# A change to a kernel

A Trainium2 kernel in Tile. Each change is traced through the code before it is run; then its result is given, and at the end why.

## The inputs

From the reference program:

~~~python
D_MODEL = 1024
BATCH = 1
SEQ = 512
DEPTH = 1
HEAD_DIM = 64
N_HEADS = 8
N_KV_HEADS = 2
GROUP = N_HEADS // N_KV_HEADS
WINDOW = 128
BLOCK = 128
ATTN_SCALE = HEAD_DIM ** -0.5
ATTN_WIDTH = N_HEADS * HEAD_DIM
KV_WIDTH = N_KV_HEADS * HEAD_DIM
CONV_GROUPS = 8
CONV_WIDTH = CONV_GROUPS * 64
CONV_K = 3
IN_WIDTH = ATTN_WIDTH + 2 * KV_WIDTH + 3 * CONV_WIDTH + 2 * D_MODEL
D_FF = 2816
FFN_CONV_K = 3
NORM_EPS = 1e-5
HEAD_DIM_2 = D_MODEL // 16
NSA_HEADS = 6
NSA_KV_GROUPS = 2
NSA_HPG = NSA_HEADS // NSA_KV_GROUPS
CMP_BLOCK = 32
CMP_STRIDE = 16
CMP_HIDDEN = 2 * HEAD_DIM_2
SLC_BLOCK = 64
SLC_TOPN = 16
WINDOW_2 = 512
NSA_QBLOCK = 64
FORCE_BONUS = 1000.0
NEG_BIG = -1e30
LB_FLOOR = 1e-30
SB_HEADS = 4
SB_QBLOCK = 128
HG_HEADS = 6
HG_KDIM = HEAD_DIM_2
HG_VDIM = HEAD_DIM_2
HG_CHUNK = 64
NUM_BUCKETS = 32
MAX_DISTANCE = 128
D_NSA = NSA_HEADS * HEAD_DIM_2
D_KV = NSA_KV_GROUPS * HEAD_DIM_2
D_SB = SB_HEADS * HEAD_DIM_2
D_HG = HG_HEADS * HG_VDIM
LN_EPS = 1e-5
def setup_inputs(seed=0):
    out = dict(first_inputs(seed))
    for name, value in second_inputs(seed + 1).items():
        if name != "x":
            out[name + "_2"] = value
    return out
def setup_inputs(seed=0):
    import zlib
    import numpy as np
    out = dict(_drawn_inputs(seed))
    spreads = {}
    factors = {'sinks': 8.0,
     'ffn_norm': 3.853,
     'cmp_pos_2': 8.0,
     'w_ck1_2': 5.496,
     'w_ck2_2': 5.618,
     'hg_norm_w_2': 5.923,
     'ln_b_2': 2.667,
     'rel_bias_2': 5.353}
    for name, (base, spread) in spreads.items():
        noise = np.random.default_rng([zlib.crc32(name.encode()), seed]).standard_normal(out[name].shape)
        drawn = base * np.exp(spread * noise) if base else spread * noise
        out[name] = jnp.asarray(drawn.astype(out[name].dtype))
    for name, factor in factors.items():
        out[name] = (out[name] * factor).astype(out[name].dtype)
    return out
~~~

## The kernel

This version passes the check below. Parts that the changes do not touch are left out, as marked.

~~~python
import math
from contextlib import ExitStack
import numpy as np
import concourse.bass as bass
import concourse.tile as tile
from concourse import mybir
from concourse._compat import with_exitstack
F32 = mybir.dt.float32
F32R = mybir.dt.float32r
BF16 = mybir.dt.bfloat16
U8 = mybir.dt.uint8
AF = mybir.ActivationFunctionType
ALU = mybir.AluOpType
AX = mybir.AxisListType
P = 128
T = 512
D = 1024
KT = 8
NEG = -1e30
ALPHA = 2.0 ** 0.25
NFF = 22
SM = {}
_off = 0
for _n, _w in (
    ("mix", 8), ("ffn", 8), ("fin", 8), ("bin", 34), ("cw", 12), ("fcw", 132),
    ("sink", 8), ("pos", 32), ("hgn", 3), ("lb", 3),
):
    SM[_n] = (_off, _w)
    _off += _w
SMW = _off
CM = {}
_off = 0
for _n, _w in (
    ("ident", 128), ("bones", 128), ("ntri", 128), ("m8", 128),
    ("band", 256), ("valid", 1),
):
    CM[_n] = (_off, _w)
    _off += _w
CMW = _off
IN2 = {}
for _n, _c in (("nq", 3), ("kc", 0), ("vc", 0), ("ks", 0), ("vs", 0), ("kw", 0), ("vw", 0), ("bq", 2), ("bk", 2),
               ("bv", 2), ("gq", 3), ("gf", 3), ("gi", 3), ("z", 8)):
    for _i in range(max(_c, 1)):
        IN2[(_n, _i) if _c else _n] = len(IN2)
WARM = 10
RATE_A = [0.593, 0.587, 0.591, 0.741, 0.778]
RATE_B = [0.318, 0.367, 0.286, 0.332, 0.497]
ORDER = [('gf', 0), ('gq', 0), 'kc', ('gi', 0), 'ng', 'vc', ('nq', 0), ('gf', 1), ('gq', 1), ('nq', 2), 'kw', 'ks', 'vs', ('bq', 0), ('gi', 1), ('gf', 2), 'vw', ('bk', 0), ('nq', 1), ('bv', 0), ('gq', 2), ('gi', 2), ('bq', 1), ('bk', 1), ('bv', 1)]
SEQ = [('g', 0), ('g', 1), ('b', 0), ('g', 2), ('b', 1)]
KORD = [6, 5, 7, 0, 3, 1, 4, 2]
ORDER += [("z", _c) for _c in KORD]
@with_exitstack
def tile_net(ctx, tc, a, out):
    nc = tc.nc
    V, A, G, TE = nc.vector, nc.scalar, nc.gpsimd, nc.tensor
    PSUM = bass.MemoryType.PSUM
    cp = ctx.enter_context(tc.tile_pool(name="cp", bufs=1))
    wp = ctx.enter_context(tc.tile_pool(name="wp", bufs=2))
    xp = ctx.enter_context(tc.tile_pool(name="xp", bufs=16))
    hp = ctx.enter_context(tc.tile_pool(name="hp", bufs=1))
    qp = ctx.enter_context(tc.tile_pool(name="qp", bufs=8))
    dp = ctx.enter_context(tc.tile_pool(name="dp", bufs=1, space=bass.MemoryType.DRAM))
    pm = ctx.enter_context(tc.tile_pool(name="pm", bufs=1, space=PSUM))
    count = [0]
    def nm(s):
        count[0] += 1
        return f"{s}{count[0]}"
    SLOTS = {"r": 8, "np": 20, "gp": 8, "hk": 8, "lv": 6, "bi": 6, "nk": 8, "dk": 4}
    def tl(tag, d=F32):
        return hp.tile([P, T], d, tag=tag, name=nm(tag), bufs=SLOTS[tag])
    def xt(d=F32R):
        return xp.tile([P, T], d, tag="x", name=nm("x"))
    def rt(d=F32):
        return tl("r", d)
    turn = [0]
    def wk(d=F32):
        turn[0] += 1
        return tl("dk" if turn[0] % 3 == 0 else "nk", d)
    def of(tag):
        return lambda d=F32: tl(tag, d)
    def small(w):
        return qp.tile([P, w], F32, tag=f"q{w}", name=nm("q"), bufs={6: 1, 8: 4, 20: 4, 32: 2, 192: 2, 64: 5}.get(w, 6))
    PB = {"m": 2, "ga": 2, "gb": 2, "oa": 1, "ob": 1}
    def bank(tag):
        return pm.tile([P, T], F32, tag=tag, name=nm("p" + tag), bufs=PB[tag])
    def stt(o, i0, s, i1, op0, op1):
        V.scalar_tensor_tensor(o, i0, s, i1, op0, op1)
    def tt(o, i0, i1, op):
        V.tensor_tensor(o, i0, i1, op)
    def mm(o, l, r, start=True, stop=True):
        return TE.matmul(o, l, r, start=start, stop=stop)
    def run(products, after=()):
        with tc.high_priority(offset=1000):
            for p in products:
                i = p().ins
                for z in after:
                    tc.add_manual_dep(i, z.ins.name, mybir.DependencyInfo(
                        mybir.DependencyClass.Sync, mybir.DependencyReason.DATA), reason="run")
    def later(*a):
        return lambda: mm(*a)
    done = set()
    act6 = []
    def need(*keys):
        while not all(k in done for k in keys):
            yield None
    def paced(g, rate):
        for c in g:
            yield c if c is None else c / rate
    def drive(*tasks):
        live = [[0.0, rate, g] for g, rate in tasks]
        while live:
            for t in sorted(live, key=lambda z: z[0]):
                try:
                    c = next(t[2])
                except StopIteration:
                    live.remove(t)
                    break
                if c is not None:
                    t[0] += c / t[1]
                    break
            else:
                raise RuntimeError("nothing can go on")
    def raw_tile():
        return wp.tile([P, 8, P], F32, tag="raw", name=nm("raw"), bufs=2)
    def fetch(src, nk, w=P):
        raw = raw_tile()[:, :nk, :w]
        nc.sync.dma_start(raw, src)
        return raw
    def split_w(raw, cuts=(0, 8)):
        nk, w = raw.shape[1], raw.shape[2]
        wh = wp.tile([P, 8, P], F32R, tag="wh", name=nm("wh"), bufs=2)[:, :nk, :w]
        wl = wp.tile([P, 8, P], F32R, tag="wl", name=nm("wl"), bufs=2)[:, :nk, :w]
        with tc.high_priority(offset=100):
            for c0, c1 in zip(cuts, cuts[1:]):
                c = slice(c0, min(c1, nk))
                A.copy(wh[:, c], raw[:, c])
                tt(wl[:, c], raw[:, c], wh[:, c].bitcast(F32), ALU.subtract)
        return wh, wl
    class Weights:
        def __init__(self, srcs):
            self.srcs, self.raw, self.w, self.n = srcs, [], [], 0
        def ahead(self, loads, splits):
            while len(self.raw) < min(loads, len(self.srcs)):
                self.raw.append(fetch(*self.srcs[len(self.raw)]))
            while len(self.w) < min(splits, len(self.raw)):
                self.w.append(split_w(self.raw[len(self.w)]))
        def take(self):
            n = self.n
            self.n += 1
            self.ahead(n + 4, n + 2)
            return self.w[n]
    def dense(ws, xs, use, pre=None, tag="m", rows=P, hold=None):
        ps = bank(tag)[:rows]
        k, c = 0, 0
        while k < len(xs):
            wh, wl = ws.take()
            for n in range(wh.shape[1]):
                xh, xl = xs[k]
                mm(ps, wh[:, n], xh, k == 0, False)
                mm(ps, wh[:, n], xl, False, False)
                mm(ps, wl[:, n], xh, False, k == len(xs) - 1)
                k += 1
                c += 1
                if c == 2:
                    c = 0
                    yield 1.3
        if hold is not None and pre is None:
            hold.append((use, ps))
        else:
            if pre:
                pre()
            for u, p in hold or ():
                u(p)
            use(ps)
        yield 0.65 * c
    def alt(n):
        return ("m", "oa", "m", "ob")[n % 4]
    def split(src, scale=None, new=None):
        h, l = new(F32R), new(F32R)
        if scale is None:
            A.copy(h, src)
            tt(l, src, h.bitcast(F32), ALU.subtract)
        else:
            A.activation(h, src, AF.Copy, scale=scale)
            stt(l, src, scale, h.bitcast(F32), ALU.mult, ALU.subtract)
        return h, l
    def last_act():
        return next(i for i in reversed(nc.cur_bb.bb.instructions) if i.engine == mybir.EngineType.Activation)
    def act_set(name):
        tc.keep_in_program_order(A.preload_act_table_set(name))
    def rsqrt(ms, dst, wk=wk):
        y = wk()
        if not act6:
            act_set("natural_log_exp_and_others")
        A.activation(y, ms, AF.Ln)
        A.activation(y, y, AF.Exp, scale=-0.5)
        t = wk()
        tt(t, y, y, ALU.mult)
        tt(t, t, ms, ALU.mult)
        V.tensor_scalar(t, t, -0.5, 1.5, ALU.mult, ALU.add)
        tt(dst, y, t, ALU.mult)
    def rms_scale(sq, dst):
        ps = bank("gb")
        for n, s in enumerate(sq):
            mm(ps, ones, s, n == 0, n == len(sq) - 1)
        ms = wk()
        V.tensor_scalar(ms, ps, 1.0 / D, 1e-5, ALU.mult, ALU.add)
        rsqrt(ms, dst)
    class Squares:
        def __init__(self):
            self.acc = None
        def add(self, src):
            s = wk()
            A.activation(s, src, AF.Square)
            if self.acc is None:
                self.acc = s
            else:
                G.tensor_tensor(self.acc, self.acc, s, ALU.add)
    def rs_tile(n):
        return cp.tile([P, T], F32, tag="rs", name=n, bufs=1)
    smt = cp.tile([P, SMW], F32, tag="smt", name="smt")
    nc.sync.dma_start(smt, a["small"])
    W1 = Weights([(a["w_in"][n], 8) for n in range(34)])
    raw = raw_tile()
    W1.raw.append(raw)
    xin = []
    cuts = (0, 2, 4, 8)
    for k in range(KT):
        t = tl("np")
        nc.sync.dma_start(t, a["xT"][k])
        xin.append(t)
        if k < 3:
            c = slice(cuts[k], cuts[k + 1])
            nc.sync.dma_start(raw[:, c], a["w_in"][0, :, c])
        elif k == 5:
            W1.ahead(2, 0)
    W1.ahead(3, 0)
    cst = cp.tile([P, CMW], F32, tag="cst", name="cst")
    nc.sync.dma_start(cst, a["const"])
    def S(n, i=0, w=None):
        o, full = SM[n]
        return smt[:, o + i:o + i + (full if w is None else w)]
    def C(n):
        o, w = CM[n]
        return cst[:, o:o + w]
    ident = C("ident")
    def const_col(v):
        t = cp.tile([P, 1], F32, tag=nm("cc"), name=nm("cc"))
        G.memset(t, v)
        return t
    one = const_col(1.0)
    eps = const_col(1e-5 / (ALPHA * ALPHA))
    ones = cp.tile([P, P], F32, tag="ones", name="ones")
    G.memset(ones, 1.0)
    warm = bank("gb")
    for _ in range(WARM):
        mm(warm[:, 0:P], ones, ones)
    W1.w.append(split_w(raw, cuts))
    xs = [split(xin[k], S("mix", k, 1), xt) for k in range(KT)]
    sq = []
    with tc.issue_after(last_act()):
        for k in range(KT):
            s = wk()
# ... lines 264 to 275 left out
    def scaled(ps, r, dst=None):
        t = wk() if dst is None else dst
        tt(t, ps, r, ALU.mult)
        return t
    bh = cp.tile([P, 34], F32, tag="bh", name="bh")
    V.tensor_scalar(bh, S("bin"), 0.5, None, ALU.mult)
    b8 = cp.tile([P, 4], F32, tag="b8", name="b8")
    V.tensor_scalar(b8, S("bin", 0, 4), 0.125, None, ALU.mult)
    def to_nat(src, dst, tag="ga"):
        ps = bank(tag)
        for i in range(4):
            TE.transpose(ps[:, i * P:(i + 1) * P], src[:, i * P:(i + 1) * P], ident)
        A.copy(dst, ps)
    def split_q(t, new):
        q = [new(F32R), new(F32R)]
        for g in range(2):
            h, o = slice(64 * g, 64 * g + 64), slice(64 - 64 * g, 128 - 64 * g)
            A.copy(q[g][h], t[h])
            tt(q[g][o], t[h], q[g][h].bitcast(F32), ALU.subtract)
        return q
    def split_k(t, new, newl=None):
        k, low = [new(F32R), new(F32R)], [(newl or new)(F32R) for _ in range(2)]
        for g in range(2):
            h, o = slice(64 * g, 64 * g + 64), slice(64 - 64 * g, 128 - 64 * g)
            A.copy(k[g][h], t[h])
            A.copy(k[g][o], t[h])
            for x in (h, o):
                tt(low[g][x], t[h], k[g][h].bitcast(F32), ALU.subtract)
        return k, low
    def scores(o, q, k, g, qc, kc):
        mm(o, q[g][:, qc], k[0][g][:, kc], True, False)
        mm(o, q[g][:, qc], k[1][g][:, kc], False, True)
# ... lines 308 to 312 left out
    def use_in(n):
        def use(ps):
# ... lines 315 to 318 left out
            elif n == 4:
                t = scaled(ps, rstd1)
                A.activation(t, t, AF.Identity, bias=S("bin", 4, 1))
                kv1["k"] = split_k(t, of("hk"))
            elif n == 5:
                t = scaled(ps, rstd1)
                A.activation(t, t, AF.Identity, bias=S("bin", 5, 1))
                to_nat(t, vn)
            elif n < 18:
# ... lines 328 to 332 left out
                elif c == 1:
                    A.activation(t, t, AF.Identity, bias=b)
                    u = wk()
                    stt(u, cur["cc"], S("bin", n - 1, 1), t, ALU.add, ALU.mult)
                    y = wk()
                    A.activation(y, u, AF.Copy, scale=S("cw", 3 * j + 2, 1))
                    stt(y[:, 1:], u[:, :T - 1], S("cw", 3 * j + 1, 1), y[:, 1:], ALU.mult, ALU.add)
                    stt(y[:, 2:], u[:, :T - 2], S("cw", 3 * j, 1), y[:, 2:], ALU.mult, ALU.add)
                    cur["y"] = y
                else:
                    stt(t, t, b, cur["y"], ALU.add, ALU.mult)
                    conv[j] = split(t, None, of("np"))
            else:
                j = n - 18
                t = scaled(ps, rstd1)
                g = tl("bi" if j < 6 else "lv" if j < 12 else "hk" if j < 15 else "np")
                A.activation(g, t, AF.Tanh, bias=bh[:, n:n + 1], scale=0.5)
                gates[j] = g
            done.add(("in", n))
        return use
    def in_proj():
        hold = []
        for n in range(34):
            yield from dense(W1, xs, use_in(n), (lambda: rms_scale(sq[:1], rstd1)) if n == 1 else None,
                             alt(n) if n < 4 else "m", hold=hold if n < 2 else None)
    def softmax_a(j, ip):
        ss = [bank(t) for t in ("ga", "gb")]
        lo = [P if ip == 0 and u == 0 else 0 for u in range(2)]
        for u in range(2):
            i = 2 * ip + u
            for hh in range(2):
                scores(ss[hh][:, u * 256 + lo[u]:u * 256 + 256], qT[j], kv1["k"], hh,
                       slice(i * P, (i + 1) * P), slice((i - 1) * P + lo[u], (i + 1) * P))
        st = small(20)
        sbs = [wk(), wk()]
        for hh in range(2):
            sk = S("sink", j + 4 * hh, 1)
            for u in range(2):
                c = slice(u * 256 + lo[u], u * 256 + 256)
                n = 2 * hh + u
                V.tensor_tensor_reduce(
                    sbs[hh][:, c], ss[hh][:, c], C("band")[:, lo[u]:], 1.0, sk, ALU.add, ALU.max, st[:, n:n + 1]
                )
        V.tensor_scalar(st[:, 4:8], st[:, 0:4], -1.0, None, ALU.mult)
        for n in range(4):
            hh, u = divmod(n, 2)
            c = slice(u * 256 + lo[u], u * 256 + 256)
            A.activation(sbs[hh][:, c], sbs[hh][:, c], AF.Exp, bias=st[:, 4 + n:5 + n], accum_out=st[:, 8 + n:9 + n])
        for hh in range(2):
            A.activation(
                st[:, 12 + 2 * hh:14 + 2 * hh], st[:, 4 + 2 * hh:6 + 2 * hh], AF.Exp, bias=S("sink", j + 4 * hh, 1)
            )
        tt(st[:, 8:12], st[:, 8:12], st[:, 12:16], ALU.add)
        V.reciprocal(st[:, 16:20], st[:, 8:12])
        for n in range(4):
            hh, u = divmod(n, 2)
            c = slice(u * 256 + lo[u], u * 256 + 256)
            V.tensor_scalar(sbs[hh][:, c], sbs[hh][:, c], st[:, 16 + n:17 + n], None, ALU.mult)
        return sbs, lo
    def softmax_b(j, ip, po, sbs, lo):
        pts, ends = [], []
        for hh in range(2):
            ps = bank("ga" if hh == 0 else "gb")
            for u in range(2):
                for b in range(lo[u] // P, 2):
                    c = slice((2 * u + b) * P, (2 * u + b + 1) * P)
                    TE.transpose(ps[:, c], sbs[hh][:, c], ident)
            pT = wk()
            c = slice(lo[0], T)
            ends.append(V.tensor_copy(pT[:, c], ps[:, c]) if hh == 0 else A.copy(pT[:, c], ps[:, c]))
            pts.append(pT)
        yield 1.0
        todo = []
        for u in range(2):
            i = 2 * ip + u
            bs = list(range(lo[u] // P, 2))
            for b in bs:
                sblk = i + b - 1
# ... lines 411 to 457 left out
    def use_out(e):
        def use(ps):
            xr = wk()
            nc.sync.dma_start(xr, a["xT"][e])
            hs[e] = rt()
            tt(hs[e], ps, xr, ALU.add)
            hn[e] = split(hs[e], S("ffn", e, 1), xt)
            sqs.add(hs[e])
        return use
# ... lines 467 to 472 left out
        f, half = divmod(n, 2)
# ... lines 474 to 490 left out
    d1 = dp.tile([6, 1024], F32, tag="d1", name="d1")
    d2 = dp.tile([6, 128, 1024], F32, tag="d2", name="d2")
# ... lines 493 to 495 left out
        oh = wk()
        nc.sync.dma_start(oh[0:33], a["onehot"][:, 512 * i:512 * i + 512])
        ps = bank("ga")
# ... lines 499 to 507 left out
    x2 = [None] * 8
    sqs = Squares()
    Wd = Weights([(a["w_down"][e, :, k0:k0 + n], n) for e in range(8) for k0, n in ((0, 8), (8, 8), (16, 6))])
    def use_down(e):
        def use(ps):
            tt(hs[e], ps, hs[e], ALU.add)
            x2[e] = split(hs[e], S("fin", e, 1), xt)
            sqs.add(hs[e])
        return use
    for e in range(8):
        drive((dense(Wd, hid, use_down(e), tag=alt(e)), 1.0))
    rstd3 = rs_tile("rs3")
    rcol = cp.tile([P, 4], F32, tag="rcol", name="rcol")
    lbs = cp.tile([P, 24], F32, tag="lbs", name="lbs")
    L = S("lb")
    def lower_bounds():
        tt(lbs[:, 0:3], L, L, ALU.subtract)
        tc.keep_in_program_order(A.activation(lbs[:, 0:3], lbs[:, 0:3], AF.Exp))
        V.reciprocal(lbs[:, 3:6], lbs[:, 0:3])
        tt(lbs[:, 3:6], lbs[:, 0:3], lbs[:, 3:6], ALU.mult)
        tt(lbs[:, 6:9], lbs[:, 3:6], lbs[:, 3:6], ALU.subtract)
        V.tensor_scalar(lbs[:, 9:12], lbs[:, 6:9], 1e-30, 2.0 ** 50, ALU.max, ALU.mult)
        A.activation(lbs[:, 9:12], lbs[:, 9:12], AF.Ln)
        V.tensor_scalar(lbs[:, 9:12], lbs[:, 9:12], -50.0 * math.log(2.0), None, ALU.add)
        V.tensor_scalar(lbs[:, 12:15], lbs[:, 6:9], -1.0, 1.0, ALU.mult, ALU.add)
        A.activation(lbs[:, 15:18], lbs[:, 12:15], AF.Ln)
        tt(lbs[:, 18:21], lbs[:, 15:18], lbs[:, 9:12], ALU.subtract)
    def norm3():
        act_set("natural_log_exp_and_others")
        act6.append(1)
        rms_scale([sqs.acc], rstd3)
        lower_bounds()
    W2 = Weights([(a["w_gate"], 8, 18) if key == "ng" else (a["w_in_2"][IN2[key]], 8) for key in ORDER])
    cmi = cp.tile([P, 3, P], U8, tag="cmi", name="cmi")
    cmf = tl("nk")[:, 0:384]
    nc.sync.dma_start(cmf, a["cmask"])
    G.tensor_copy(cmi, cmf.rearrange("p (m t) -> p m t", m=3))
    pr = {}
    mixed = [None] * 8
    outs = [None] * 8
    rmask = cp.tile([P, T], BF16, tag="rmask", name="rmask")
    G.memset(rmask, 1.0)
    G.memset(rmask.rearrange("p (n w) -> p n w", w=64)[:, :, 0:1], 0.0)
    trir = cp.tile([P, 3, P], F32R, tag="trir", name="trir")
    A.copy(trir[:, 0], C("ntri"))
    A.activation(trir[:, 1], ones, AF.Copy, scale=-1.0)
    A.copy(trir[:, 2], ident)
    dk, hk, nk = of("dk"), of("hk"), of("nk")
    def pairs(t):
        return t.rearrange("p (n w) -> p n w", w=2)
    def forget(c, f):
        la, l1, dl = (lbs[:, o + c:o + c + 1] for o in (9, 15, 18))
        e = dk()
        A.activation(e, f, AF.Abs)
        A.activation(e, e, AF.Exp, scale=-1.0)
        A.activation(e, e, AF.Ln, bias=one)
        stt(e, f, 0.0, e, ALU.min, ALU.subtract)
        k = tl("gp")
        tt(k, e, f, ALU.subtract)
        A.activation(k, k, AF.Exp, bias=l1)
        mx = dk()
        V.tensor_scalar(mx, e, l1, la, ALU.add, ALU.max)
        A.activation(e, e, AF.Abs, bias=dl)
        A.activation(e, e, AF.Exp, scale=-1.0)
        A.activation(e, e, AF.Ln, bias=one)
        tt(mx, mx, e, ALU.add)
        b = tl("gp")
        V.tensor_tensor_scan(b, rmask, mx, 0.0, ALU.mult, ALU.add)
        pr["gk", c], pr["gb", c] = k, b
    def nearest(c, v):
        k, q, b = pr["gk", c], pr["gq", c], pr["gb", c]
        s0, s1 = dk(), dk()
        tt(s0, q, k, ALU.mult)
        u, w = s1[:, 0:256], s1[:, 256:512]
        tt(u, pairs(b)[:, :, 1], pairs(b)[:, :, 0], ALU.subtract)
        A.activation(u, u, AF.Exp)
        tt(u, u, pairs(q)[:, :, 1], ALU.mult)
        tt(u, u, pairs(k)[:, :, 0], ALU.mult)
        p0, p1 = bank("ga"), bank("ga")
        mm(p0, C("bones"), s0)
        mm(p1[:, 0:256], C("bones"), u)
        o = rt()
        tt(o, p0, v, ALU.mult)
        tt(w, p1[:, 0:256], pairs(v)[:, :, 0], ALU.mult)
        tt(pairs(o)[:, :, 1], pairs(o)[:, :, 1], w, ALU.add)
        pr["go", c] = o
    gate = cp.tile([P, 4, 18], F32, tag="gate", name="gate")
    def gates2(ps):
        t = dk()[0:18]
        stt(t, ps, -1.0, rstd3[0:18], ALU.mult, ALU.mult)
        V.tensor_scalar(t, t, 80.0, None, ALU.min)
        gps = bank("gb")
        for i in range(4):
            TE.transpose(gps[:, 18 * i:18 * i + 18], t[:, i * P:(i + 1) * P], ident[0:18, 0:18])
        A.activation(gate.rearrange("p i h -> p (i h)"), gps[:, 0:72], AF.Exp)
        V.tensor_scalar(gate, gate, 1.0, None, ALU.add)
        V.reciprocal(gate, gate)
        g0 = gate[:, 0].rearrange("p (h b) -> p h b", b=3)[:, :, 0]
        V.tensor_scalar(g0, g0, C("valid"), None, ALU.mult)
    def use2(key):
        kind, c = (key, None) if isinstance(key, str) else key
        def use(ps):
            if kind == "gf":
                forget(c, scaled(ps, rstd3, dk()))
            elif kind == "gq":
                pr[key] = scaled(ps, rstd3, tl("gp"))
            elif kind == "gi":
                v = scaled(ps, rstd3, dk())
                t = tl("gp")
                to_nat(v, t)
                pr[key] = t
                nearest(c, v)
            elif kind in ("vs", "vw", "bv"):
                t = tl("gp" if kind == "bv" else "np")
                to_nat(scaled(ps, rstd3, dk()), t, "ga" if kind == "bv" else "gb")
                pr[key] = t
            elif kind in ("kc", "vc"):
                pr[key] = scaled(ps, rstd3, nk())
            elif kind == "nq":
                t = dk()
                stt(t, ps, 0.125, rstd3, ALU.mult, ALU.mult)
                pr[key] = split_q(t, of("np"))
            elif kind in ("ks", "kw"):
                pr[key] = split_k(scaled(ps, rstd3, dk()), of("np"))
            elif kind == "bq":
                t = dk()
                stt(t, ps, 0.125, rstd3, ALU.mult, ALU.mult)
                pr[key] = split_q(t, of("gp"))
            elif kind == "bk":
                pr[key] = split_k(scaled(ps, rstd3, dk()), of("np"), of("r"))
            elif kind == "ng":
                gates2(ps)
            else:
                z = scaled(ps, rstd3, dk())
                th = dk() if outs[c] else tl("gp")
                A.activation(th, z, AF.Abs)
                A.activation(th, th, AF.Exp, scale=-1.0)
                A.activation(th, th, AF.Ln, bias=one)
                stt(th, z, 0.0, th, ALU.min, ALU.subtract)
                A.activation(th, th, AF.Exp)
                tt(th, th, z, ALU.mult)
                pr[key] = th
            done.add(key)
        return use
    def finish(n):
        th, o = pr["z", n], outs[n]
        tt(th, th, o, ALU.mult)
        mixed[n] = split(th, 1.0 / ALPHA, of("lv") if n > 4 else of("bi") if n < 3 else of("gp"))
    def token_scale():
        ps = bank("gb")
        for i in range(4):
            mm(ps[:, 2 * i:2 * i + 2], rstd3[0:1, i * P:(i + 1) * P], ones[0:1, 0:2])
        V.tensor_copy(rcol, ps[:, 0:8].rearrange("p (i c) -> p i c", c=2)[:, :, 0])
    def in_proj2():
        for n, key in enumerate(ORDER):
            yield from dense(W2, x2, use2(key), norm3 if n == 0 else None,
                             "m" if n > 3 else alt(n), 18 if key == "ng" else P)
            if n == 4:
                token_scale()
        done.add("proj")
    def finishing(ns):
        for n in ns:
            while outs[n] is None or ("z", n) not in done:
                yield None
            finish(n)
            yield 0
    bias = []
    def load_bias():
        for h in range(6):
            t = tl("bi")
            nc.sync.dma_start(
                t, bass.AP(tensor=d2a.tensor, offset=d2a.offset + h * 128 * 1024 + 127, ap=[[1023, 128], [1, 512]])
            )
            bias.append(t)
    biasc = []
    def load_biasc():
        for i in range(4):
            if i % 2 == 0:
                t = tl("np")
                G.memset(t, NEG)
            v = t[:, 256 * (i % 2):256 * (i % 2) + 186].rearrange("p (h n) -> p h n", h=6)
            biasc.append(v)
            for h in range(6):
                n = 31 - 8 * (3 - i)
                o = 31 + 128 * (3 - i)
                G.tensor_copy(v[:, h, 0:n], bias[h][:, o:o + 16 * (n - 1) + 1:16])
    def compress(name, w1name, w2name):
        w1 = [nk().rearrange("p (k h) -> p k h", k=4) for _ in range(4)]
        for n in range(4):
            nc.sync.dma_start(w1[n], a[w1name][:, 4 * n:4 * n + 4])
        w2 = small(64)
        nc.sync.dma_start(w2, a[w2name])
        yield from need(name)
        src = pr[name]
        blks = [nk(), nk()]
        pos = S("pos").rearrange("p (r j) -> p r j", r=2)
        for n in range(2):
            blk = blks[n][:, 0:496].rearrange("p (j n) -> p j n", j=8)
            for g in range(2):
                s = src[64 * g:64 * g + 64]
                for par in range(2):
                    v = bass.AP(tensor=s.tensor, offset=s.offset + par + 16 * n,
                                ap=[list(s.ap[0]), [2, 8], [16, 31]])
                    V.tensor_tensor(
# ... lines 712 to 714 left out
        yield 0
        ps = bank("gb")
        for k in range(16):
            mm(ps[:, 0:62], w1[k // 4][:, k % 4], blks[k // 8][:, 62 * (k % 8):62 * (k % 8) + 62], k == 0, k == 15)
# ... lines 719 to 730 left out
    kcT = cp.tile([P, 2, 32], F32, tag="kcT", name="kcT")
    vcn = [cp.tile([P, 2, 64], F32, tag=f"vcn{h}", name=f"vcn{h}") for h in range(3)]
# ... lines 733 to 739 left out
        ps = bank("gb")
# ... lines 741 to 747 left out
        ps = bank("gb")
# ... lines 749 to 785 left out
        st = small(16)
# ... lines 787 to 850 left out
    ZP = [(0, 0), (1, 0), (2, 0), (1, 384)]
    ZW = [512, 512, 256]
    def strict(t, o):
        return G.affine_select(t[:, o:o + P], t[:, o:o + P], [[1, P]], ALU.is_gt, 0.0, base=0, channel_multiplier=-1)
# ... lines 855 to 921 left out
    def recurrence(cs):
        for c in cs:
            yield from need(("gf", c), ("gq", c), ("gi", c))
            yield from recurrence_pair(c, pr["gq", c], pr["gk", c], pr["gb", c], pr["gi", c])
    def recurrence_pair(c, q, k, b, vn_):
        def level(m):
            nb = T // (2 * m)
            def view(t):
                return t.rearrange("p (n w) -> p n w", w=2 * m)
            d = hk()
            tt(view(d), view(b), view(b)[:, :, m - 1:m].to_broadcast([P, nb, 2 * m]), ALU.subtract)
            A.activation(view(d)[:, :, :m], view(d)[:, :, :m], AF.Exp, scale=-1.0)
            A.activation(view(d)[:, :, m:], view(d)[:, :, m:], AF.Exp)
            kq = tl("lv")
            tt(view(kq)[:, :, :m], view(d)[:, :, :m], view(k)[:, :, :m], ALU.mult)
            tt(view(kq)[:, :, m:], view(d)[:, :, m:], view(q)[:, :, m:], ALU.mult)
            return kq
        def ch(t):
            return t.rearrange("p (n w) -> p n w", w=64)
        R = [slice(0, 64), slice(64, 128)]
# ... lines 942 to 944 left out
        A.activation(d, d, AF.Exp, scale=-1.0)
# ... lines 946 to 963 left out
        for hh in range(2):
# ... lines 965 to 983 left out
        def v4(t):
            return t.rearrange("p (a n w) -> p a n w", a=2, w=64)
# ... lines 986 to 1003 left out
        for hh in range(2):
            y1.append(hk())
            A.copy(y1[hh], x1[hh])
        yield 1.8
        t2 = hk()
        x1 = [bank("ga"), bank("ga")]
        run([later(x1[hh][:, P * n:P * n + P], kq128[R[hh], 256 * n:256 * n + P], kq128[R[hh], 256 * n + P:256 * n + 256])
             for n in range(2) for hh in range(2)])
        ends = []
        for hh in range(2):
            y2.append(t2[:, 256 * hh:256 * hh + 256])
            ends.append(A.copy(y2[hh], x1[hh][:, 0:256]))
        yield 1.0
        po = bank("oa")
        todo = []
        for i in range(4):
            parts = []
            for hh in range(2):
# ... lines 1022 to 1027 left out
                ][i])
            for n in range(len(parts[0])):
                for hh in range(2):
                    J, rhs = parts[hh][n]
                    todo.append(later(po[R[hh], i * P:(i + 1) * P], vn_[:, J * P + 64 * hh:J * P + 64 * hh + 64], rhs,
                                      n == 0, n == len(parts[0]) - 1))
        run(todo, ends)
        yield 2.5
        o = pr["go", c]
        tt(o, po, o, ALU.add)
        s = hk()
        A.activation(s, o, AF.Square)
        ps = bank("ga")
        mm(ps, C("bones"), s)
        ms = hk()
        V.tensor_scalar(ms, ps, 1.0 / 64, 1e-6, ALU.mult, ALU.add)
        rr = hk()
        rsqrt(ms, rr, hk)
        stt(o, o, S("hgn", c, 1), rr, ALU.mult, ALU.mult)
        outs[5 + c] = o
        yield 0.9
    def stream_a():
        for (kind, c), r in zip(SEQ, RATE_A):
            yield from paced((recurrence if kind == "g" else sticks)([c]), r)
    load_bias()
    drive((in_proj2(), 1.0), (stream_a(), 1.0), (sparse(), 1.0), (finishing(KORD), 1.0))
    wo = {}
    def load_out(half):
        for n, k in enumerate(KORD):
            rv = raw_tile()[:, 0:4].rearrange("p a b -> p (a b)")
            nc.sync.dma_start(rv, a["w_out_2"][half, k])
            wo[half, k] = split(rv, None, of("np") if half == 0 else xt if n < 6 else of("hk"))
    load_out(0)
    x2t = [[None] * 2 for _ in range(4)]
    for half in range(2):
        ps = [bank(t) for t in (("ga", "ga", "oa", "ob"), ("m", "m", "gb", "gb"))[half]]
        for k in range(4):
            h, l = x2[4 * half + k]
            for i in range(4):
                mm(ps[i][:, k * P:(k + 1) * P], h[:, i * P:(i + 1) * P], trir[:, 2], True, False)
                mm(ps[i][:, k * P:(k + 1) * P], l[:, i * P:(i + 1) * P], trir[:, 2], False, True)
        for i in range(4):
            x2t[i][half] = nk()
            with tc.high_priority(offset=100):
                A.activation(x2t[i][half], ps[i], AF.Copy, scale=rcol[:, i:i + 1])
    load_out(1)
    lng, lnb = (raw_tile().rearrange("p a b -> p (a b)") for _ in range(2))
    nc.sync.dma_start(lng, a["ln_g"].to_broadcast([P, D]))
    nc.sync.dma_start(lnb, a["ln_b"].to_broadcast([P, D]))
    bns = [small(20) for _ in range(4)]
    seen = [0] * 4
    def product(ps, n, half, i, c=slice(0, T)):
        mh, ml = (z[:, i * P:(i + 1) * P] for z in mixed[KORD[n]])
        wh, wl = (z[:, c] for z in wo[half, KORD[n]])
        mm(ps, mh, wh, n == 0, False)
        mm(ps, ml, wh, False, False)
        mm(ps, mh, wl, False, n == 7)
    def add(ps, half, i, c=slice(0, T)):
        y = x2t[i][half][:, c]
        tt(y, ps, y, ALU.add)
        V.bn_stats(bns[i][:, seen[i]:seen[i] + 6], y)
        seen[i] += 6
    po = [bank(t) for t in ("ga", "ga", "oa", "ob")]
    for n in range(KT):
        for i in range(4):
            product(po[i], n, 0, i)
    for i in range(4):
        add(po[i], 0, i)
    for i in range(4):
        for c, t in ((slice(0, T), alt(i)),) if i < 3 else ((slice(0, 256), "ob"), (slice(256, T), "gb")):
            ps = bank(t)[:, 0:c.stop - c.start]
            for n in range(KT):
                product(ps, n, 1, i, c)
            add(ps, 1, i, c)
        ag = small(8)
        V.bn_aggr(ag[:, 0:2], bns[i][:, 0:seen[i]])
        A.activation(ag[:, 3:4], ag[:, 1:2], AF.Ln, bias=eps)
        A.activation(ag[:, 3:4], ag[:, 3:4], AF.Exp, scale=-0.5)
        V.tensor_scalar(ag[:, 2:3], ag[:, 1:2], 1e-5 / (ALPHA * ALPHA), None, ALU.add)
        stt(ag[:, 4:5], ag[:, 3:4], ag[:, 2:3], ag[:, 3:4], ALU.mult, ALU.mult)
        V.tensor_scalar(ag[:, 4:5], ag[:, 4:5], -0.5, 1.5, ALU.mult, ALU.add)
        tt(ag[:, 3:4], ag[:, 3:4], ag[:, 4:5], ALU.mult)
        for hf in range(2):
            y = x2t[i][hf]
            stt(y, y, ag[:, 0:1], lng[:, T * hf:T * hf + T], ALU.subtract, ALU.mult)
            stt(y, y, ag[:, 3:4], lnb[:, T * hf:T * hf + T], ALU.mult, ALU.add)
            nc.sync.dma_start(out[i * P:(i + 1) * P, T * hf:T * hf + T], y)
def _bucket(rel):
    n = np.maximum(rel, 0)
    large = 16 + (np.log(np.maximum(n, 1).astype(np.float32) / np.float32(16))
                  / np.float32(math.log(8.0)) * np.float32(16)).astype(np.int32)
    return np.where(n < 16, n, np.clip(large, 0, 31))
def _constants():
    f = np.float32
    p = np.arange(P)
    lt = p[:, None] < p[None, :]
    c = {}
    c["ident"] = np.eye(P, dtype=f)
    c["bones"] = (p[:, None] // 64 == p[None, :] // 64).astype(f)
    c["ntri"] = -(p[:, None] >= p[None, :]).astype(f)
    c["m8"] = (lt & (p[:, None] // 8 != p[None, :] // 8)).astype(f)
    k = np.arange(256)
    band = (k[None] > p[:, None]) & (k[None] <= p[:, None] + P)
    c["band"] = np.where(band, 0.0, NEG).astype(f)
    c["valid"] = (p >= 31).astype(f)[:, None]
    const = np.concatenate([c[n] for n in CM], axis=1)
    ms = []
    for m in (4, 2, 16):
        ms.append((p[:, None] // (2 * m) == p[None] // (2 * m)) & (p[:, None] % (2 * m) < m) & (p[None] % (2 * m) >= m))
    cmi = np.concatenate(ms, axis=1).astype(f)
    rel = 511 - np.arange(1024)
    b = _bucket(rel)
    oh = np.zeros((33, 1024), f)
    ok = rel >= 0
    oh[b[ok], np.nonzero(ok)[0]] += 1.0
    oh[31, ok] -= 1.0
    oh[32, ~ok] = 1.0
    return np.ascontiguousarray(const), cmi, oh
def _cols(v):
    return v.reshape(-1, P).T
def _blocks(w):
    k, n = w.shape
    return w.reshape(k // P, P, n // P, P).transpose(2, 1, 0, 3)
def _layout(i):
    pair = lambda step: np.concatenate([np.r_[64 * j:64 * j + 64, 64 * (j + step):64 * (j + step) + 64] for j in range(step)])
    q1 = pair(4)
    cin = [q1, 512 + np.arange(256)]
    for j in range(4):
        for base in (1280, 1792, 768):
            cin.append(base + P * j + np.arange(P))
    for j in range(8):
        for base in (2304, 3328):
            cin.append(base + P * j + np.arange(P))
    cin = np.concatenate(cin)
    q2 = pair(3)
    off = np.cumsum([0, 384, 128, 128, 128, 128, 128, 128, 18, 384, 256, 256, 256, 256, 384, 384, 384, 384])
    nq, kc, vc, ks, vs, kw, vw, ng, nz, bq, bk, bv, bz, gq, gf, gi, gz = off[:-1]
    r = np.arange
    cin2 = np.concatenate([
        nq + q2, kc + r(128), vc + r(128), ks + r(128), vs + r(128), kw + r(128), vw + r(128),
        bq + r(256), bk + r(256), bv + r(256), gq + r(384), gf + r(384), gi + r(384),
        nz + q2, bz + r(256), gz + r(384),
    ])
    rmix = np.concatenate([q2, r(384, 1024)])
    f = np.float32
    w_in, w_in2 = i["w_in"][0], i["w_in_2"][0]
    const, cmi, oh = _constants()
    pos = i["cmp_pos_2"][0].reshape(16, 2, 64).transpose(2, 1, 0).reshape(64, 32)
    small = {
        "mix": _cols(i["mix_norm"][0]), "ffn": _cols(i["ffn_norm"][0]), "fin": _cols(i["final_norm"]),
        "bin": _cols(i["b_in"][0][cin]),
        "cw": i["conv_w"][0].reshape(3, 4, P).transpose(2, 1, 0).reshape(P, 12),
        "fcw": i["ffn_conv_w"][0].reshape(3, 44, P).transpose(2, 1, 0).reshape(P, 132),
        "sink": np.broadcast_to(i["sinks"][0], (P, 8)),
        "pos": np.concatenate([pos, pos], axis=0),
        "hgn": _cols(i["hg_norm_w_2"][0]), "lb": _cols(i["hg_lb_2"][0]),
    }
    up = _blocks(i["w_up"][0])
    br = np.concatenate([_blocks(i["w_attn_branch"][0][q1]), _blocks(i["w_conv_branch"][0])], axis=2)
    wo2 = i["w_out_2"][0][rmix]
    return {
        "xT": i["x"][0].T.reshape(KT, P, T),
        "small": np.concatenate([small[n] for n in SM], axis=1),
        "const": const, "cmask": cmi, "onehot": oh,
        "tbl": np.concatenate([i["rel_bias_2"], np.full((1, 6), NEG, f)], axis=0),
        "w_in": _blocks(w_in[:, cin]),
        "w_br": br,
        "w_out": _blocks(i["w_out"][0]),
        "w_up": np.stack([up[:NFF], up[NFF:]], axis=1).reshape(2 * NFF, P, KT, P),
        "w_down": _blocks(i["w_down"][0]),
        "w_in_2": _blocks(w_in2[:, cin2]),
        "w_gate": w_in2[:, ng:ng + 18].reshape(KT, P, 18).transpose(1, 0, 2),
        "w_ck1": i["w_ck1_2"][0].reshape(16, P, P).transpose(1, 0, 2), "w_ck2": i["w_ck2_2"][0],
        "w_cv1": i["w_cv1_2"][0].reshape(16, P, P).transpose(1, 0, 2), "w_cv2": i["w_cv2_2"][0],
        "w_out_2": wo2.reshape(KT, P, 2, T).transpose(2, 0, 1, 3),
        "ln_g": i["ln_g_2"], "ln_b": i["ln_b_2"],
    }
def kernel(**inputs):
    import concourse.bacc as _bacc
    from concourse.bass_utils import run_bass_kernel_spmd as _run
    nc = _bacc.Bacc("TRN2", target_bir_lowering=False, num_devices=1)
    arrays, aps = {}, {}
    for name, v in _layout({k: np.asarray(v) for k, v in inputs.items()}).items():
        v = np.ascontiguousarray(v)
        arrays[f"in_{name}"] = v
        aps[name] = nc.dram_tensor(f"in_{name}", v.shape, mybir.dt.from_np(v.dtype), kind="ExternalInput").ap()
    out = nc.dram_tensor("out_0_dram", (T, D), F32, kind="ExternalOutput").ap()
    with tile.TileContext(nc) as tc:
        tile_net(tc, aps, out)
    r = _run(nc, [arrays], core_ids=[0])
    return r.results[0]["out_0_dram"].reshape(1, T, D)
~~~

## The check

Each version is built for the chip and then run in the instruction-level simulator with its race detector on. The run must end, and the outputs must be finite and agree with the reference within bounds. A version can fail by a data race, a semaphore race, a deadlock, NaN or inf, wrong values, a read of memory that it has not written, or a refusal by the build. The simulator fills memory that was never written with NaN and refuses most reads of bytes that still belong to an earlier tile. Tile gives a tile its slot at its first write; tiles of one tag take their slots in the order in which the code first writes them, while other ready work may be reordered; a deadlock over slots is found when the kernel is built.

## Change 1, to the kernel above

~~~diff
--- before.py
+++ after.py
@@ -32,7 +32,7 @@
 _off = 0
 for _n, _w in (
     ("ident", 128), ("bones", 128), ("ntri", 128), ("m8", 128),
-    ("band", 256), ("valid", 1),
+    ("sel", 18), ("valid", 1),
 ):
     CM[_n] = (_off, _w)
     _off += _w
@@ -123,11 +123,21 @@
     def raw_tile():
         return wp.tile([P, 8, P], F32, tag="raw", name=nm("raw"), bufs=2)
     def fetch(src, nk, w=P):
-        raw = raw_tile()[:, :nk, :w]
-        nc.sync.dma_start(raw, src)
+        raw = raw_tile()[:, :nk]
+        if w < P:
+            G.memset(raw[:, :, w:], 0.0)
+            packed.append(raw)
+        nc.sync.dma_start(raw[:, :, 0:w], src)
         return raw
+    packed = []
     def split_w(raw, cuts=(0, 8)):
         nk, w = raw.shape[1], raw.shape[2]
+        if any(raw is x for x in packed):
+            both = wp.tile([P, 8, P], F32R, tag="wh", name=nm("wh"), bufs=2)
+            with tc.high_priority(offset=100):
+                A.copy(both, raw)
+                tt(both[:, :, 32:50], raw[:, :, 0:18], both[:, :, 0:18].bitcast(F32), ALU.subtract)
+            return both, None
         wh = wp.tile([P, 8, P], F32R, tag="wh", name=nm("wh"), bufs=2)[:, :nk, :w]
         wl = wp.tile([P, 8, P], F32R, tag="wl", name=nm("wl"), bufs=2)[:, :nk, :w]
         with tc.high_priority(offset=100):
@@ -157,8 +167,9 @@
             for n in range(wh.shape[1]):
                 xh, xl = xs[k]
                 mm(ps, wh[:, n], xh, k == 0, False)
-                mm(ps, wh[:, n], xl, False, False)
-                mm(ps, wl[:, n], xh, False, k == len(xs) - 1)
+                mm(ps, wh[:, n], xl, False, wl is None and k == len(xs) - 1)
+                if wl is not None:
+                    mm(ps, wl[:, n], xh, False, k == len(xs) - 1)
                 k += 1
                 c += 1
                 if c == 2:
@@ -237,6 +248,8 @@
     W1.ahead(3, 0)
     cst = cp.tile([P, CMW], F32, tag="cst", name="cst")
     nc.sync.dma_start(cst, a["const"])
+    band = tl("np")[:, 0:256]
+    nc.sync.dma_start(band, a["band"])
     def S(n, i=0, w=None):
         o, full = SM[n]
         return smt[:, o + i:o + i + (full if w is None else w)]
@@ -371,7 +384,7 @@
                 c = slice(u * 256 + lo[u], u * 256 + 256)
                 n = 2 * hh + u
                 V.tensor_tensor_reduce(
-                    sbs[hh][:, c], ss[hh][:, c], C("band")[:, lo[u]:], 1.0, sk, ALU.add, ALU.max, st[:, n:n + 1]
+                    sbs[hh][:, c], ss[hh][:, c], band[:, lo[u]:], 1.0, sk, ALU.add, ALU.max, st[:, n:n + 1]
                 )
         V.tensor_scalar(st[:, 4:8], st[:, 0:4], -1.0, None, ALU.mult)
         for n in range(4):
@@ -593,13 +606,14 @@
         pr["go", c] = o
     gate = cp.tile([P, 4, 18], F32, tag="gate", name="gate")
     def gates2(ps):
-        t = dk()[0:18]
-        stt(t, ps, -1.0, rstd3[0:18], ALU.mult, ALU.mult)
-        V.tensor_scalar(t, t, 80.0, None, ALU.min)
+        t = dk()
+        stt(t, ps, -1.0, rstd3, ALU.mult, ALU.mult)
         gps = bank("gb")
         for i in range(4):
-            TE.transpose(gps[:, 18 * i:18 * i + 18], t[:, i * P:(i + 1) * P], ident[0:18, 0:18])
-        A.activation(gate.rearrange("p i h -> p (i h)"), gps[:, 0:72], AF.Exp)
+            mm(gps[:, 18 * i:18 * i + 18], t[:, i * P:(i + 1) * P], C("sel"))
+        flat = gate.rearrange("p i h -> p (i h)")
+        V.tensor_scalar(flat, gps[:, 0:72], 80.0, None, ALU.min)
+        A.activation(flat, flat, AF.Exp)
         V.tensor_scalar(gate, gate, 1.0, None, ALU.add)
         V.reciprocal(gate, gate)
         g0 = gate[:, 0].rearrange("p (h b) -> p h b", b=3)[:, :, 0]
@@ -661,7 +675,7 @@
     def in_proj2():
         for n, key in enumerate(ORDER):
             yield from dense(W2, x2, use2(key), norm3 if n == 0 else None,
-                             "m" if n > 3 else alt(n), 18 if key == "ng" else P)
+                             "m" if n > 3 else alt(n))
             if n == 4:
                 token_scale()
         done.add("proj")
@@ -1056,24 +1070,16 @@
         for n, k in enumerate(KORD):
             rv = raw_tile()[:, 0:4].rearrange("p a b -> p (a b)")
             nc.sync.dma_start(rv, a["w_out_2"][half, k])
-            wo[half, k] = split(rv, None, of("np") if half == 0 else xt if n < 6 else of("hk"))
+            wo[half, k] = split(rv, None, of("np") if half == 0 else xt)
     load_out(0)
-    x2t = [[None] * 2 for _ in range(4)]
-    for half in range(2):
-        ps = [bank(t) for t in (("ga", "ga", "oa", "ob"), ("m", "m", "gb", "gb"))[half]]
-        for k in range(4):
-            h, l = x2[4 * half + k]
-            for i in range(4):
-                mm(ps[i][:, k * P:(k + 1) * P], h[:, i * P:(i + 1) * P], trir[:, 2], True, False)
-                mm(ps[i][:, k * P:(k + 1) * P], l[:, i * P:(i + 1) * P], trir[:, 2], False, True)
-        for i in range(4):
-            x2t[i][half] = nk()
-            with tc.high_priority(offset=100):
-                A.activation(x2t[i][half], ps[i], AF.Copy, scale=rcol[:, i:i + 1])
-    load_out(1)
     lng, lnb = (raw_tile().rearrange("p a b -> p (a b)") for _ in range(2))
     nc.sync.dma_start(lng, a["ln_g"].to_broadcast([P, D]))
     nc.sync.dma_start(lnb, a["ln_b"].to_broadcast([P, D]))
+    x2f = []
+    for k, (h, l) in enumerate(x2):
+        x2f.append(tl("hk" if k < 4 else "np"))
+        G.tensor_tensor(x2f[k], h.bitcast(F32), l.bitcast(F32), ALU.add)
+    load_out(1)
     bns = [small(20) for _ in range(4)]
     seen = [0] * 4
     def product(ps, n, half, i, c=slice(0, T)):
@@ -1087,12 +1093,23 @@
         tt(y, ps, y, ALU.add)
         V.bn_stats(bns[i][:, seen[i]:seen[i] + 6], y)
         seen[i] += 6
+    x2t = [[None] * 2 for _ in range(4)]
+    def residual(half, tags):
+        for i in range(4):
+            ps = bank(tags[i])
+            for k in range(4):
+                TE.transpose(ps[:, k * P:(k + 1) * P], x2f[4 * half + k][:, i * P:(i + 1) * P], ident)
+            x2t[i][half] = nk()
+            with tc.high_priority(offset=100):
+                A.activation(x2t[i][half], ps, AF.Copy, scale=rcol[:, i:i + 1])
     po = [bank(t) for t in ("ga", "ga", "oa", "ob")]
     for n in range(KT):
         for i in range(4):
             product(po[i], n, 0, i)
+    residual(0, ("m", "m", "gb", "gb"))
     for i in range(4):
         add(po[i], 0, i)
+    residual(1, ("m", "m", "gb", "gb"))
     for i in range(4):
         for c, t in ((slice(0, T), alt(i)),) if i < 3 else ((slice(0, 256), "ob"), (slice(256, T), "gb")):
             ps = bank(t)[:, 0:c.stop - c.start]
@@ -1128,7 +1145,9 @@
     c["m8"] = (lt & (p[:, None] // 8 != p[None, :] // 8)).astype(f)
     k = np.arange(256)
     band = (k[None] > p[:, None]) & (k[None] <= p[:, None] + P)
-    c["band"] = np.where(band, 0.0, NEG).astype(f)
+    c["sel"] = np.zeros((P, 18), f)
+    c["sel"][np.arange(18), np.arange(18)] = 1.0
+    c["sel"][32 + np.arange(18), np.arange(18)] = 1.0
     c["valid"] = (p >= 31).astype(f)[:, None]
     const = np.concatenate([c[n] for n in CM], axis=1)
     ms = []
@@ -1142,7 +1161,7 @@
     oh[b[ok], np.nonzero(ok)[0]] += 1.0
     oh[31, ok] -= 1.0
     oh[32, ~ok] = 1.0
-    return np.ascontiguousarray(const), cmi, oh
+    return np.ascontiguousarray(const), cmi, oh, np.where(band, 0.0, NEG).astype(f)
 def _cols(v):
     return v.reshape(-1, P).T
 def _blocks(w):
@@ -1171,7 +1190,7 @@
     rmix = np.concatenate([q2, r(384, 1024)])
     f = np.float32
     w_in, w_in2 = i["w_in"][0], i["w_in_2"][0]
-    const, cmi, oh = _constants()
+    const, cmi, oh, band = _constants()
     pos = i["cmp_pos_2"][0].reshape(16, 2, 64).transpose(2, 1, 0).reshape(64, 32)
     small = {
         "mix": _cols(i["mix_norm"][0]), "ffn": _cols(i["ffn_norm"][0]), "fin": _cols(i["final_norm"]),
@@ -1188,7 +1207,7 @@
     return {
         "xT": i["x"][0].T.reshape(KT, P, T),
         "small": np.concatenate([small[n] for n in SM], axis=1),
-        "const": const, "cmask": cmi, "onehot": oh,
+        "const": const, "band": band, "cmask": cmi, "onehot": oh,
         "tbl": np.concatenate([i["rel_bias_2"], np.full((1, 6), NEG, f)], axis=0),
         "w_in": _blocks(w_in[:, cin]),
         "w_br": br,
~~~

### Trace

1. Hunks in order.
- `CM`: `("band", 256)` becomes `("sel", 18)`; `CMW` goes 769 to 531.
- `fetch`: the raw view keeps all 128 columns; a narrow load gets a `G.memset` of the rest and is listed in `packed`.
- `split_w`: a packed raw goes to one F32R tile of tag `wh`, and no `wl` tile is made.
- `dense`: the third product is skipped when `wl is None`; the stop flag moves.
- `band` becomes an `np` tile loaded from `a["band"]`; `softmax_a` reads it.
- `gates2`: all 128 rows, four products with `C("sel")`, and the clamp after the sum.
- `in_proj2`: the row argument is dropped.
- `load_out`: half 1 goes entirely to `xt`; the block that made `x2t` is removed; `lng, lnb` now come before `load_out(1)`; `x2f` takes four `hk` and four `np` tiles.
- `residual` makes `x2t` by transposes through `m` and `gb`.
- Host: `sel` is built and `band` is passed as an array of its own.

2. Does `raw is x` hold for the gate weights? `fetch` appends and returns the same object, `Weights.raw` stores it, and `ahead` passes `self.raw[len(self.w)]`. The identity holds. The first W1 raw comes straight from `raw_tile()`, so it is not in `packed` and takes the ordinary path.

3. Are all bytes of the packed raw written? `G.memset(raw[:, :, w:], 0.0)` covers columns 18 to 127 and the DMA covers 0 to 17, for all eight k. The regions are disjoint. `A.copy(both, raw)` reads all of it after both writers, since Tile tracks them. `both[:, :, 32:50]` is then overwritten with the low parts, a write after the copy to the same tile, which Tile orders. All columns of `both` are defined.

4. Is the accumulation group right? For k=0 the first product starts; the middle ones have neither flag; for k=7 the second product has stop `wl is None and k == 7`, true. Rows 0–17 hold wh·(xh+xl), and rows 32–49 hold wl·(xh+xl). The rest are zero. The extra wl·xl term only brings the sum closer to exact. `ps = bank(tag)[:rows]` is now 128 rows, matching the 128 weight columns.

5. `gates2`: lhsT is `t[:, i*P:(i+1)*P]`, [128, 128], and rhs is `sel`, [128, 18]. The output is [128 tokens, 18] and equals t[h] + t[32+h], because `sel` has ones at (h, h) and (32+h, h). The columns used are 72 of one bank. Each of the four groups starts afresh and needs no later accumulation, so clearing the bank's bits loses nothing. The Trainium skill's PSUM page says that only bits are cleared, never data. VectorE then reads one PSUM tensor and writes `flat` in SBUF. The clamp at 80 precedes Exp, so no overflow arises there. `rstd3` is a full [P, T] tile.

6. `sel` and `band` on the host: `const` is concatenated over the names of `CM`, 512+18+1 = 531 columns, as `CMW` expects. `_constants` returns four values and `_layout` unpacks four. `a["band"]` is [128, 256], the shape of the view. Whether an omitted line still uses `C("band")` cannot be seen.

7. Slots of `np`, 20 in all. At the start there are eight `xin` tiles plus `band`, nine. The `xin` tiles are read by early splits, while `band` ends with the last `softmax_a`. At the end, `load_out(0)` takes 8 × 2 = 16, and `x2f[4..7]` takes 4: exactly 20. Earlier `np` tiles on printed lines have readers placed before this, so the count fits.

8. Slots of `xt`, 16 in all. The eight pairs of `x2` fill them. `load_out(1)` wants 16 more. The last readers of `x2` are the projection and `G.tensor_tensor(x2f[k], ...)`. Those adds need only `hk` (4 of 8) and `np` slots, and stand before `load_out(1)`. No cycle through this tag. The adds read SBUF only, legal for GpSimd, and their F32 sum is what the former identity products produced.

9. `residual`: during it `po` holds ga, ga, oa and ob. The tags m and gb have two banks each, each freed by its own activation after four transposes. `x2t` takes eight `nk` tiles, all 8 slots, as before. `rcol` was written by `token_scale`. `residual(0, ...)` stands before `add(po[i], 0, i)`, so `x2t[i][0]` exists.

10. Slots of `raw`: `raw_tile` has `bufs=2`. Who holds them as `load_out(1)` begins? `load_out(0)` cycles eight `rv` tiles, each freed by its split. Next comes `lng, lnb = (raw_tile()... for _ in range(2))`, with `nc.sync.dma_start(lng, ...)` and the same for `lnb`. Their first writes take slot 0 and slot 1. Then `load_out(1)` asks for `rv = raw_tile()` and writes it by `nc.sync.dma_start(rv, a["w_out_2"][1, 6])`. That needs a third slot.

11. When can `lng` be released? Its last reader is `stt(y, y, ag[:, 0:1], lng[:, T*hf:...])` for i=3, hf=1; `lnb` is read just after. For i=0 already, that stt reads `ag`, written from `V.bn_aggr(ag[:, 0:2], bns[i][:, 0:seen[i]])` after `add(ps, 1, 0, c)`. This add reads `ps` from `product(ps, n, 1, 0, c)`, whose weights are `wo[1, KORD[n]]`. With n=0 that is `wo[1, 6]`, the split of the very `rv` that waits for a slot.

12. Could reordering escape it? Tiles of one tag are first written in code order, so `lng` and `lnb` precede every half-1 `rv`. Both are whole tiles of the same tag, and no other raw tile is live to be freed. The cycle is rv(1,6) → release of `lng` or `lnb` → final stt → half-1 products → rv(1,6). In the version before, `load_out(1)` stood ahead of `lng, lnb`, so its eight `rv` tiles cycled through free slots.

13. Weighing: the numeric changes and the other tags close. The raw-slot cycle is independent of timing and is found when the slots are allocated, before any simulated instruction. The forecast is a deadlock reported at the build.

Verdict before the run: it deadlocks (chance of passing: 2 in 100).

### Result

The version deadlocked.

~~~text
DeadlockException: Deadlock detected!
Tile raw1671_8638 (needed by I-8639, InstDMACopy from kernel.py::1072) is waiting for a slot of tag 'raw' of pool 'wp' (bufs=2); all of that tag's slots are held by raw1661_8618, raw1662_8619.
If the tiles on a line above must be live at the same time, raise bufs= for their tag or give some of them another tag.
  line 1234, in kernel: with tile.TileContext(nc) as tc:
~~~

## Trying a fix

Steps 10 to 12 found it. `raw1661_8618` and `raw1662_8619` are `lng` and `lnb`; eight `x2f` names later, `raw1671_8638` is the first half-1 `rv`, written by I-8639, and `bufs=2` leaves it no slot. The repair must first-write every `rv` before them.

~~~diff
--- before.py
+++ after.py
@@ -1073,7 +1073,4 @@
             wo[half, k] = split(rv, None, of("np") if half == 0 else xt)
     load_out(0)
-    lng, lnb = (raw_tile().rearrange("p a b -> p (a b)") for _ in range(2))
-    nc.sync.dma_start(lng, a["ln_g"].to_broadcast([P, D]))
-    nc.sync.dma_start(lnb, a["ln_b"].to_broadcast([P, D]))
     x2f = []
     for k, (h, l) in enumerate(x2):
@@ -1081,4 +1078,7 @@
         G.tensor_tensor(x2f[k], h.bitcast(F32), l.bitcast(F32), ALU.add)
     load_out(1)
+    lng, lnb = (raw_tile().rearrange("p a b -> p (a b)") for _ in range(2))
+    nc.sync.dma_start(lng, a["ln_g"].to_broadcast([P, D]))
+    nc.sync.dma_start(lnb, a["ln_b"].to_broadcast([P, D]))
     bns = [small(20) for _ in range(4)]
     seen = [0] * 4
~~~

The eight half-1 `rv` tiles now cycle through the two raw slots, each released by its split, and `lng` and `lnb` take them last. Those splits need 16 `xt` slots, which the `x2f` adds, still placed before `load_out(1)`, release. The `np` count stays at 16 + 4 = 20. The remaining risk is a second fault that the deadlock hid, in the packed gate weights or in `residual`; both traced clean, so a pass is likely. Chance of passing: 85 in 100.

The patched version passed the check.

The pass confirms that the cycle is gone and that no second fault lay behind it for the check; the patched version was not run on a chip. The patch cures the fault and keeps the rest of the change, giving up only the early place of the `ln_g` and `ln_b` loads. "must first-write every `rv` before them" is too strong: a tag of their own for `lng` and `lnb`, if space allows, would also break the cycle.

## Why change 1 failed

The rule is the stated one that a tile gets its slot at its first write and that tiles of one tag are first written in code order; the slot count comes from `bufs=2`. Before the change, `load_out(1)` stood ahead of `lng, lnb`. Each half-1 `rv` gave its slot back after its own split, and the two long-lived tiles came last, with nothing of tag `raw` behind them.

On a chip. The build stops while the instructions are being ordered, so no program exists and nothing reaches a chip.

The trace in hindsight. The forecast was right, and steps 10 to 12 decided it. Step 7, "Earlier `np` tiles on printed lines have readers placed before this", could not be complete, since code that may use `np` tiles is left out. Step 6 likewise left open whether an omitted line reads `C("band")`. The pass of the patched version, which keeps every other edit of change 1, settles both: the slot counts of steps 7 to 9 close at the build, and no line that is run asks `CM` for `band`. The packed gate weights of steps 2 to 5 held in the simulator.

To carry over. When a load of long-lived tiles is moved ahead of a loop that uses the same tag, count the tag's slots and follow the last reader of the long-lived tiles. If that reader needs what the loop loads and no slot is left over, the build cannot order it.
